# A change to a kernel

A Trainium2 kernel in raw Bass. Each change is traced through the code before it is run; then its result is given, and at the end why.

## The inputs

From the reference program:

~~~python
D_MODEL = 1024
BATCH = 1
SEQ = 512
DEPTH = 1
DEC_BATCH = 8
DEC_SEQ = 8
PAST_LEN = 1024
PAGE_SIZE = 128
N_HEADS = 16
N_KV_HEADS = 2
HEAD_DIM = 64
GROUP = N_HEADS // N_KV_HEADS
WINDOW = 128
ATTN_BLOCK = WINDOW
Q_W = N_HEADS * HEAD_DIM
KV_W = N_KV_HEADS * HEAD_DIM
CONV_DIM = D_MODEL
CONV_WIDTH = 3
IN_SPLITS = (
    Q_W,
    Q_W + KV_W,
    Q_W + 2 * KV_W,
    Q_W + 2 * KV_W + CONV_DIM,
    Q_W + 2 * KV_W + 2 * CONV_DIM,
    Q_W + 2 * KV_W + 3 * CONV_DIM,
    Q_W + 2 * KV_W + 3 * CONV_DIM + D_MODEL,
)
IN_COLS = Q_W + 2 * KV_W + 3 * CONV_DIM + 2 * D_MODEL
N_EXPERTS = 64
TOP_K = 6
N_GROUPS = 8
TOPK_GROUPS = 4
EXPERT_FF = 256
SHARED_FF = 256
ROUTED_SCALE = 2.5
MOE_BLOCK = 128
PLE_DIM = 256
LN_EPS = 1e-5
DN_ALPHA = (2 * DEPTH) ** 0.25
DN_BETA = (8 * DEPTH) ** -0.25
kernel_name = "hybrid_swa_sink_shortconv_moe_deepnorm_step"
~~~

The reference program's inputs, by name, type and shape:

~~~text
x_prompt: float32 [1, 512, 1024]
x_sample: float32 [8, 8, 1024]
p_prompt: float32 [1, 1, 512, 256]
p_sample: float32 [1, 8, 8, 256]
state_win_k: float32 [1, 8, 128, 2, 64]
state_win_v: float32 [1, 8, 128, 2, 64]
state_conv: float32 [1, 8, 2, 1024]
w_in: float32 [1, 1024, 6400]
attn_sinks: float32 [1, 16]
conv_w: float32 [1, 3, 1024]
w_attn_out: float32 [1, 1024, 1024]
w_conv_out: float32 [1, 1024, 1024]
w_o: float32 [1, 1024, 1024]
ln1_g: float32 [1, 1024]
ln1_b: float32 [1, 1024]
w_router: float32 [1, 1024, 64]
router_bias: float32 [1, 64]
w_e_gate: float32 [1, 64, 1024, 256]
w_e_up: float32 [1, 64, 1024, 256]
w_e_down: float32 [1, 64, 256, 1024]
w_s_gate: float32 [1, 1024, 256]
w_s_up: float32 [1, 1024, 256]
w_s_down: float32 [1, 256, 1024]
w_ple_gate: float32 [1, 1024, 1024]
w_ple_proj: float32 [1, 256, 1024]
ln2_g: float32 [1, 1024]
ln2_b: float32 [1, 1024]
~~~

## The kernel

This version passes the check below. Parts that the changes do not touch are left out, as marked.

~~~python
from contextlib import ExitStack
import numpy as np
import concourse.bass as bass
from concourse import mybir
F32 = mybir.dt.float32
F32R = mybir.dt.float32r
BF16 = mybir.dt.bfloat16
I32 = mybir.dt.int32
U32 = mybir.dt.uint32
ALU = mybir.AluOpType
ACT = mybir.ActivationFunctionType
AX = mybir.AxisListType
P = 128
D = 1024
KC = D // P
SEQ, NB_S, S_S = 512, 8, 8
NS = NB_S * S_S
T = SEQ + NS
HALF = T // 2
NT = (T + P - 1) // P
N_HEADS, N_KV, HD = 16, 2, 64
NPAIR_H = N_HEADS // N_KV
WIN = 128
NBLK = SEQ // WIN
KEYS_S = WIN + NS
Q_W, KV_W = N_HEADS * HD, N_KV * HD
PLE = 256
NE, TOPK, NGRP, TOPG = 64, 6, 8, 4
FF = 256
ROUTED_SCALE = 2.5
ALPHA = 2 ** 0.25
LN_EPS = 1e-5
NPE = NE // 2
SLOT = 64
MAXPASS = NPE + T * TOPK // SLOT + 2
BIG = 1e30
PAD_V = 5000.0
COL_K, COL_CB = Q_W, Q_W + 2 * KV_W
COL_CC, COL_CH = COL_CB + D, COL_CB + 2 * D
COL_GA, COL_GC = COL_CB + 3 * D, COL_CB + 4 * D
GW = 256
G_Q, G_GA, G_AO, G_C, G_GC, G_WO, G_PP, G_SG, G_SU, G_PG, G_SD = 1, 5, 9, 13, 25, 33, 37, 38, 39, 40, 44
N_GROUPS_W = 45
def pack_constants():
    neg = -BIG
    ident = np.eye(P, dtype=np.float32)
    q, k = np.arange(P)[:, None] + P, np.arange(2 * P)[None]
    band = (q - k >= 0) & (q - k < WIN)
    first = band & (k >= P)
# ... lines 50 to 61 left out
    iota64 = np.tile(np.arange(64, dtype=np.float32), (P, 1))
    iota128 = np.tile(np.arange(128, dtype=np.float32), (P, 1))
    iota_pass = np.tile(np.arange(MAXPASS, dtype=np.float32), (P, 1))
    side = np.tile((np.arange(NE) % 2 * SLOT).astype(np.float32), (P, 1))
# ... lines 66 to 73 left out
    def __init__(self, base, it=0, per=0):
        self.base = base
        self.v = base + it * per
        self.par = base % 2
        self.half = base // 2 + it * (per // 2)
def decoder_step(nc, x_prompt, x_sample, p_prompt, p_sample, win_k, win_v, conv_state, w_in, sinks,
# ... lines 80 to 83 left out
    with ctx:
        base0 = (nc.sbuf_base + 31) // 32 * 32
        def at(name, shape, dt, off):
            return nc.alloc_sbuf_tensor_at(name, shape, dt, offset=base0 + off)
        def sem(name):
            return ctx.enter_context(nc.semaphore(name))
        o_a, o_c, o_ring = 0, 36864, 73728
# ... lines 91 to 131 left out
        small = [o_h + 22528]
        def sm(name, shape, dt):
            size = {F32: 4, I32: 4, U32: 4, F32R: 4, BF16: 2}[dt] * int(np.prod(shape[1:]))
            t = at(name, shape, dt, small[0])
            small[0] += (size + 31) // 32 * 32
            return t
        ident = sm("ident", [P, P], F32)
# ... lines 139 to 149 left out
        ds = sm("ds", [P, 2, 2], F32)
# ... lines 151 to 161 left out
        tabx = sm("tabx", [P, MAXPASS], U32)
        taby = sm("taby", [P, MAXPASS], U32)
        n_pass = sm("n_pass", [1, NPE], I32)
        cum_pass = sm("cum_pass", [1, NPE], I32)
        stats = at("stats", [P, NT, 4, 6], F32, o_stats)
        proj = ctx.enter_context(nc.psum_tensor("proj", [P, 4, 512], F32))
        att = ctx.enter_context(nc.psum_tensor("att", [P, 4, 512], F32))
        def slot(i):
            return proj[:, 2 * i:2 * i + 2, 0:HALF]
# ... lines 171 to 215 left out
        NTK = NT * TOPK
        hot = at("hot", [P, NTK, NE], F32, 181248)
        picked = at("picked", [P, NTK, NE], F32, 188928)
        tab_a = at("tab_a", [P, TOPK, P], F32, 196608)
        tab_b = at("tab_b", [P, TOPK, MAXPASS], F32, 199680)
        rt = [201792]
        rt_small = [o_a + 30208]
        def rsm(name, shape, dt, pool=rt):
            size = {F32: 4, I32: 4, U32: 4, BF16: 2}[dt] * int(np.prod(shape[1:]))
            t = at(name, shape, dt, pool[0])
            pool[0] += (size + 31) // 32 * 32
            return t
# ... lines 228 to 241 left out
        ebest = rsm("ebest", [P, NT, 8], F32, rt_small)
        eidx = rsm("eidx", [P, NT, 8], U32, rt_small)
        eidx_f = rsm("eidx_f", [P, NT, TOPK], F32, rt_small)
        xg = at("xg", [P, D], F32, 172032)
        xt = at("xt", [P, KC, P], F32, 176128)
        ysb = at("ysb", [P, D], F32, 180224)
        sg = at("sg", [P, FF], F32, 184320)
        g_e = at("g_e", [P, FF], F32, 185344)
        h_e = at("h_e", [P, FF], F32, 186368)
        ht_e = at("ht_e", [P, 2, P], F32, 187392)
        w_exp = [at(f"w_exp{i}", [P, 2, 3 * KC * FF], F32, o) for i, o in enumerate((o_c, o_b))]
        y_buf = [at(f"y_buf{i}", [P, TOPK, D], F32, o) for i, o in enumerate((86016, o_b))]
        g2b2 = at("g2b2", [P, 2, D], F32, 110592)
# ... lines 255 to 257 left out
        nmax = rsm("nmax", [P, NPE], F32)
        npass_i = rsm("npass_i", [P, NPE], I32)
        npass_f = rsm("npass_f", [P, NPE], F32, rt_small)
        cums = [at(f"cums{i}", [P, NPE], F32, o_a + 30208 + 128 * i) for i in range(2)]
        assert rt[0] <= 208640 and rt_small[0] <= o_a + 34816, (rt[0], rt_small[0] - o_a)
        slot_j, col_j = (at(n, [P, NTK], F32, o_a + 34816 + 128 * i)
                                 for i, n in enumerate(("slot_j", "col_j")))
        ssum = at("ssum", [P, NT], F32, o_a + 34816 + 384)
        tab_f = at("tab_f", [P, MAXPASS], F32, o_a + 34816 + 416)
        tab_e = at("tab_e", [P, MAXPASS], F32, o_a + 34816 + 768)
        tab_i = at("tab_i", [P, MAXPASS], I32, o_a + 34816 + 1120)
        tab_s = at("tab_s", [P, MAXPASS], I32, o_a + 34816 + 1472)
        gidx_col = at("gidx_col", [P, 1], U32, o_a + 34816 + 1824)
        sidx_col = at("sidx_col", [P, 1], U32, o_a + 34816 + 1856)
        x2_d = nc.dram_tensor("x2_rows", [T, D], F32)
        y_d = nc.dram_tensor("expert_rows", [T * TOPK, D], F32)
        def tile_bank(t):
            return proj[:, t, :] if t < 4 else att[:, 0, :]
        def pg_bank(t):
            return proj[:, 2 + t, :] if t < 2 else att[:, t - 2, :]
        ld_p, ld_res, ld_rt, ld_ln1, ld_ln2 = (sem(n) for n in ("ld_p", "ld_res", "ld_rt", "ld_ln1", "ld_ln2"))
# ... lines 279 to 286 left out
        pg_ready, pg_read = sem("pg_ready"), sem("pg_read")
        tb_ready, tb_used, routed, res_done = (sem(n) for n in ("tb_ready", "tb_used", "routed", "res_done"))
        sd_ready, sd_read = sem("sd_ready"), sem("sd_read")
        x_zero, gathered, scattered = sem("x_zero"), sem("gathered"), sem("scattered")
        wx = [sem(f"wx{i}") for i in range(2)]
        xtr, xt_a, xt_d = sem("xtr"), sem("xt_a"), sem("xt_d")
        gu_ready, sg_ready, h_ready, htr, ht_ready = (sem(n) for n in ("gu_ready", "sg_ready", "h_ready", "htr", "ht_ready"))
        y_mm, y_a, y_dv = sem("y_mm"), sem("y_a"), sem("y_dv")
# ... lines 295 to 299 left out
        QUADS = [(t, c) for t in range(NT) for c in range(2)]
        CHUNKS_AT = [2, 2, 2, 2, 1, 1, 2, 2, 1, 1]
        def ntok(t):
            return P if t < NT - 1 else NS
        def two(ap):
            return ap.rearrange("p (a n) -> p a n", a=2)
        def row(t, m):
            return t[:, bass.ds(m, 1), :].rearrange("p o n -> p (o n)")
        def halves(g):
            for i in range(2):
                raw, hi, lo = (t[:, g.par, :].rearrange("p (c x n) -> p c x n", c=KC, x=4) for t in (w_raw, w_hi, w_lo))
                yield raw[:, :, i:4:2, :], hi[:, :, 2 * i:2 * i + 2, :], lo[:, :, 2 * i:2 * i + 2, :]
        def split_hi(act, g, used=None, count=None):
            act.wait_ge(w_dma[g.par], (g.half + 1) * 32)
            if used is not None:
                act.wait_ge(used, count)
            elif g.base >= 2:
                act.wait_ge(mm_ready[1], g.v - 1)
            if G_Q <= g.base < G_GA:
                for raw, hi, _ in halves(g):
                    last = nc.scalar.activation(hi, raw, ACT.Copy)
                last.then_inc(hi_done, 1)
            else:
                nc.scalar.activation(w_hi[:, g.par, :], w_raw[:, g.par, :], ACT.Copy).then_inc(hi_done, 1)
        def split_lo(dve, g):
            dve.wait_ge(hi_done, g.v + 1)
            if G_Q <= g.base < G_GA:
                for raw, hi, lo in halves(g):
                    last = nc.vector.tensor_tensor(lo, raw, hi.bitcast(F32), ALU.subtract)
                last.then_inc(w_ready, 1)
            else:
                nc.vector.tensor_tensor(w_lo[:, g.par, :], w_raw[:, g.par, :], w_hi[:, g.par, :].bitcast(F32),
                                        ALU.subtract).then_inc(w_ready, 1)
        def past(e, i):
            e.sem_inc(passed[i], 1)
        def pass_counts(e, p, prev=None):
            return e.value_load(n_pass[0:1, bass.ds(p, 1)], min_val=1, max_val=T // SLOT)
        def total_passes(e):
            return e.value_load(cum_pass[0:1, NPE - 1:NPE], min_val=NPE, max_val=MAXPASS - 1)
        @block.sync
        def _(sp):
            def load(g, w, c0):
                src = w[0].rearrange("(c p) n -> p c n", p=P)[:, :, bass.ds(c0, GW)]
                if g.base >= 2:
                    sp.wait_ge(w_ready, g.v - 1)
                    if not isinstance(g.v, int):
                        past(nc.sync, 4)
                sp.dma_start(w_raw[:, g.par, :].rearrange("p (c n) -> p c n", c=KC),
                             src).then_inc(w_dma[g.par], 32)
            load(Step(0), w_in, COL_K)
            wq = w_in[0][:, 0:Q_W].rearrange("(c p) (h n) -> p c h n", p=P, h=2)
            for j in range(4):
                g = Step(G_Q + j)
                if j:
                    sp.wait_ge(w_ready, g.v - 1)
                for e in range(2):
                    sp.dma_start(w_raw[:, g.par, :].rearrange("p (c h n) -> p c h n", c=KC, h=2)[:, :, e, :],
# ... lines 357 to 361 left out
            with sp.Fori(0, 2) as it:
                for i in range(2):
                    g = Step(G_AO + i, it, 2)
                    sp.wait_ge(w_ready, g.v - 1)
                    past(nc.sync, 4)
                    for e in range(2):
                        sp.dma_start(w_raw[e * HD:(e + 1) * HD, g.par, :].rearrange("p (c n) -> p c n", c=KC),
                                     wao[e][:, :, bass.ds(it * 2 * GW + i * GW, GW)]).then_inc(w_dma[g.par], 16)
            with sp.Fori(0, 2) as it:
                for i in range(6):
# ... lines 372 to 380 left out
            def load_wide(g, w):
                sp.wait_ge(w_ready, g.v - 1)
                sp.dma_start(w_raw[:, g.par, :].rearrange("p (c n) -> p c n", c=2), wide(w)).then_inc(w_dma[g.par], 32)
            load_wide(Step(G_PP), w_pp)
            load(Step(G_SG), w_sg, 0)
            load(Step(G_SU), w_su, 0)
            for j in range(4):
                load(Step(G_PG + j), w_pg, j * GW)
            load_wide(Step(G_SD), w_sd)
            def load_pair(p, i):
                for e in range(2):
                    for k, (w, c) in enumerate(((w_eg, KC), (w_eu, KC), (w_ed, 2))):
                        src = w[0][bass.ds(p * 2 + e, 1)].rearrange("o (p c) n -> p (o c n)", c=c)
                        sp.dma_start(w_exp[i][:, e, k * KC * FF:(k + 1) * KC * FF], src).then_inc(wx[i], 16)
            sp.wait_ge(pg_ready, 4 * NT + 1)
            sp.wait_ge(w_ready, N_GROUPS_W)
            load_pair(0, 0)
            sp.wait_ge(res_done, 1)
            sp.wait_ge(routed, 1)
            load_pair(1, 1)
            with sp.Fori(0, NPE // 2 - 1) as it:
                for i in range(2):
                    done = sp.value_load(cum_pass[0:1, bass.ds(it * 2 + i, 1)], min_val=1, max_val=MAXPASS - 1)
                    sp.wait_ge(y_mm, done)
                    past(nc.sync, 4)
                    load_pair(it * 2 + (2 + i), i)
            k_all = total_passes(sp)
            sp.wait_ge(scattered, k_all * 16 + 16)
            past(nc.sync, 4)
            for t in range(NT):
                w = ntok(t)
                if t >= 2:
                    sp.wait_ge(y_used, t - 1)
                sp.dma_start(y_buf[t % 2][0:w, :, :], y_d[t * P * TOPK:(t * P + w) * TOPK, :]
                             .rearrange("(p j) n -> p j n", j=TOPK)).then_inc(ld_y[t % 2], 16)
            for t in range(NT):
                w = ntok(t)
                sp.wait_ge(y_done, t + 1)
                dst = y_prompt[0, t * P:(t + 1) * P] if t < NT - 1 else y_sample.rearrange("b s n -> (b s) n")
                sp.dma_start(dst, res[0:w, t, :]).then_inc(y_out, 16)
            sp.wait_ge(y_out, NT * 16)
        @block.gpsimd
        def _(pool):
            nc.gpsimd.memset(k_t[:, 0:WIN], 0.0).then_inc(zeroed, 1)
            nc.gpsimd.memset(v_tok[:, 0, :], 0.0).then_inc(zeroed, 1)
            pool.wait_ge(kv_tok_ready, 1)
            pool.dma_start(nk_p[0, 0].rearrange("w g d -> w (g d)"), k_tok[:, 0, :]).then_inc(st_out, 16)
            pool.dma_start(nv_p[0, 0].rearrange("w g d -> w (g d)"), v_tok[:, NT - 1, :]).then_inc(st_out, 16)
            for b in range(NB_S):
                pool.dma_start(nk_s[0, b, WIN - S_S:WIN].rearrange("w g d -> w (g d)"),
                               k_tok[b * S_S:(b + 1) * S_S, 1, :]).then_inc(st_out, 16)
                pool.dma_start(nv_s[0, b, WIN - S_S:WIN].rearrange("w g d -> w (g d)"),
                               v_tok[b * S_S:(b + 1) * S_S, NT, :]).then_inc(st_out, 16)
            pool.wait_ge(cn_out, 1)
            pool.dma_start(nconv_p[0, 0], cn_tok[0:2, :]).then_inc(st_out, 16)
            pool.dma_start(nconv_s[0].rearrange("b j n -> (b j) n"), cn_tok[2:18, :]).then_inc(st_out, 16)
            for g in range(G_SG, N_GROUPS_W):
                pool.wait_ge(w_ready, g)
                pool.wait_ge(hi_done, g + 1)
                nc.gpsimd.tensor_tensor(w_lo[:, g % 2, :], w_raw[:, g % 2, :], w_hi[:, g % 2, :].bitcast(F32),
                                        ALU.subtract).then_inc(w_ready, 1)
            pool.wait_ge(sd_ready, 2 * NT)
            pool.dma_start(g2b2[:, 0, :], ln2_g[0].partition_broadcast(P)).then_inc(scattered, 16)
            nc.gpsimd.memset(xg[:, :], 0.0).then_inc(x_zero, 1)
            pool.wait_ge(routed, 1)
            pool.wait_ge(x2_out, 16 * NT)
            pool.wait_ge(x_zero, 1)
            def gather(k):
                nc.gpsimd.tensor_copy(gidx_col[:, :], tabx[:, bass.ds(k, 1)])
                pool.drain()
                pool.indirect_dma_start(out=xg[:, :], out_offset=None, in_=x2_d[:, :],
                                        in_offset=bass.IndirectOffsetOnAxis(ap=gidx_col[:, 0:1], axis=0),
                                        bounds_check=T - 1, oob_is_err=False).then_inc(gathered, 16)
            gather(0)
            k_all = total_passes(pool)
            with pool.Fori(0, k_all) as k:
                pool.wait_ge(xtr, k + 1)
                past(nc.gpsimd, 3)
                gather(k + 1)
                pool.wait_ge(y_a, k + 2)
                pool.wait_ge(y_dv, k + 2)
                past(nc.gpsimd, 3)
                nc.gpsimd.tensor_copy(sidx_col[:, :], taby[:, bass.ds(k, 1)])
                pool.drain()
                pool.indirect_dma_start(out=y_d[:, :], out_offset=bass.IndirectOffsetOnAxis(ap=sidx_col[:, 0:1], axis=0),
                                        in_=ysb[:, :], in_offset=None, bounds_check=T * TOPK - 1,
                                        oob_is_err=False).then_inc(scattered, 16)
            pool.wait_ge(scattered, k_all * 16 + 16)
            past(nc.gpsimd, 3)
            pool.wait_ge(gathered, k_all * 16 + 16)
            past(nc.gpsimd, 3)
            pool.wait_ge(st_out, (2 + 2 * NB_S + 2) * 16)
            pool.wait_ge(win_out, 32)
        @block.scalar
        def _(act):
            act.dma_start(ident[:, :], const1[:, 0:P]).then_inc(ld_x, 16)
            act.dma_start(x_tok[:, 0:NT - 1, :], xp).then_inc(ld_x, 16)
            act.dma_start(x_tok[0:NS, NT - 1, :], xs).then_inc(ld_x, 16)
# ... lines 479 to 483 left out
            act.dma_start(sel16[:, :], const1[:, C1_W - 16:C1_W]).then_inc(ld_sink, 16)
            act.dma_start(sink16[:, :], sinks[0].partition_broadcast(P)).then_inc(ld_sink, 16)
            act.dma_start(cache_k[:, :, :], win_k[0].rearrange("b w g d -> w b (g d)")).then_inc(ld_ck, 16)
            act.dma_start(cache_v[:, :, :], win_v[0].rearrange("b w g d -> w b (g d)")).then_inc(ld_cv, 16)
# ... lines 488 to 491 left out
            for n, (t, c) in enumerate(QUADS):
                act.wait_ge(tr_x, n + 1)
                w = ntok(t)
                nc.scalar.activation(h_hi[:, 4 * c:4 * c + 4, t * P:t * P + w],
                                     att[:, n % 4, :].rearrange("p (c n) -> p c n", c=4)[:, :, 0:w],
                                     ACT.Copy).then_inc(x_hi, 1)
            split_hi(act, Step(0))
            split_hi(act, Step(1))
            act.wait_ge(mm_ready[0], 1)
            nc.scalar.activation(two(k_t[:, WIN:]), slot(0), ACT.Copy).then_inc(mm_free[0], 1)
            for j in range(4):
                split_hi(act, Step(G_Q + 1 + j))
                act.wait_ge(mm_ready[0], j + 2)
                nc.scalar.activation(two(q_t[:, 2 * j, :]), slot(0), ACT.Copy, scale=HD ** -0.5).then_inc(mm_free[0], 1)
                if j == 0:
                    act.wait_ge(tr_kv, 1)
                    nc.scalar.activation(cache_kt[:, :, :].rearrange("p (a b) n -> p a (b n)", a=2), att[:, 2:4, :],
                                         ACT.Copy).then_inc(ckt_ready, 1)
            act.wait_ge(s_sub, 1)
            nc.scalar.activation(s_s[:, :, :], s_s[:, :, :], ACT.Exp)
# ... lines 512 to 598 left out
            for t in range(NT):
                w = ntok(t)
                act.wait_ge(p_tr, t + 1)
                nc.scalar.activation(pt_hi[:, :, t * P:t * P + w],
                                     att[:, 1 + t % 3, 0:2 * P].rearrange("p (c n) -> p c n", c=2)[:, :, 0:w],
                                     ACT.Copy).then_inc(p_hi, 1)
            act.wait_ge(ld_rt, 48)
            nc.scalar.activation(rw_hi[:, :, :], rw_raw[:, :, :], ACT.Copy).then_inc(rw_h, 1)
            for r0, r1, t0, t1 in ((0, P, 0, NT - 1), (0, NS, NT - 1, NT)):
                act.wait_ge(var_ready, 1)
# ... lines 609 to 611 left out
            for n, (t, c) in enumerate(QUADS):
                w = ntok(t)
                act.wait_ge(pp_ready, n + 1)
                nc.scalar.activation(ppo[0:w, t, c * 512:(c + 1) * 512], proj[0:w, n % 4, :], ACT.Copy).then_inc(pp_read, 1)
            split_hi(act, Step(G_SU), pp_ready, 2 * NT)
            for n, (t, c) in enumerate(QUADS):
                w = ntok(t)
                act.wait_ge(x2_tr, n + 1)
                nc.scalar.activation(xt_hi[:, 4 * c:4 * c + 4, t * P:t * P + w],
                                     att[:, n % 4, :].rearrange("p (c n) -> p c n", c=4)[:, :, 0:w],
                                     ACT.Copy).then_inc(x2_hi, 1)
            for t in range(NT):
                w = ntok(t)
                act.dma_start(x2_d[t * P:t * P + w, :], res[0:w, t, :]).then_inc(x2_out, 16)
            act.wait_ge(rt_ready, 1)
            logits = att[:, 3, 0:NT * NE].rearrange("p (t n) -> p t n", t=NT)
            nc.scalar.activation(scores[:, 0:NT - 1, :], logits[:, 0:NT - 1, :], ACT.Sigmoid)
            nc.scalar.activation(scores[0:NS, NT - 1, :], logits[0:NS, NT - 1, :], ACT.Sigmoid).then_inc(sc_ready, 1)
            for m in range(2):
                act.wait_ge(su_ready, m + 1)
                if m == 0:
                    act.wait_ge(pp_ready, 2 * NT)
                nc.scalar.activation(two(hs_f[:, m, :]), (proj, att)[m][:, 0:2, 0:HALF], ACT.Sigmoid).then_inc(ss_ready, 1)
            split_hi(act, Step(G_PG), su_ready, 2)
            with act.Fori(0, 2) as it:
                for h in range(2):
                    split_hi(act, Step(G_PG + h + 1, it, 2), pg_ready, (it * 2 + h) * NT + 1)
                    for t in range(NT):
# ... lines 640 to 642 left out
                        nc.scalar.activation(sgo[0:w, t, bass.ds((it * 2 + h) * GW, GW)], pg_bank(t)[0:w, 0:GW],
                                             ACT.Sigmoid).then_inc(pg_read, 1)
            act.wait_ge(hs_ready, 2)
            nc.scalar.activation(hs_hi[:, :, :], hs_f[:, :, :], ACT.Copy).then_inc(hs_hd, 1)
            act.wait_ge(sd_ready, 2 * NT)
            act.dma_start(g2b2[:, 1, :], ln2_b[0].partition_broadcast(P)).then_inc(ld_ln2, 16)
            def xt_half(k):
                act.wait_ge(xtr, k + 1)
                nc.scalar.activation(xt[:, 0:4, :].rearrange("p c n -> p (c n)"), proj[:, 0, :], ACT.Copy).then_inc(xt_a, 1)
            xt_half(0)
            act.wait_ge(routed, 1)
            k_all = total_passes(act)
            with act.Fori(0, k_all) as k:
                act.wait_ge(gu_ready, k + 1)
                nc.scalar.activation(sg[:, :], att[:, 0, 0:FF], ACT.Sigmoid).then_inc(sg_ready, 1)
                xt_half(k + 1)
                act.wait_ge(htr, k + 1)
                nc.scalar.activation(ht_e[:, :, :].rearrange("p c n -> p (c n)"), att[:, 1, 0:FF], ACT.Copy).then_inc(ht_ready, 1)
                act.wait_ge(y_mm, k + 1)
                act.wait_ge(scattered, k * 16 + 16)
                nc.scalar.activation(ysb[:, 0:512], proj[:, 2, :], ACT.Copy).then_inc(y_a, 1)
            for t in range(NT):
                w = ntok(t)
                act.wait_ge(var_ready, 2 + t)
                nc.scalar.activation(rstd[0:w, t:t + 1], mv[0:w, t, 1:2], ACT.Sqrt, bias=eps[0:w, :]).then_inc(std_ready, 1)
        @block.tensor
        def _(pe):
# ... lines 670 to 690 left out
            def group(g, src_hi, src_lo):
                for i in range(2):
                    for c in range(KC):
                        chunk(g, i, c, src_hi, src_lo)
# ... lines 695 to 742 left out
                    def pv(mb):
                        pe.wait_ge(pt_read, u0 + 4 * mb + 4 + 1)
                        pe.wait_ge(o_lo, b0 + mb + 1)
                        for c in range(2):
                            for e in range(2):
                                r = slice(e * HD, (e + 1) * HD)
                                last = nc.tensor.matmul(att[r, 3, :], v_blk[h][:, c, r],
                                                        p_t[:, c, e, :, :].rearrange("p m q -> p (m q)"),
                                                        start=(c == 0), stop=(c == 1))
                        last.then_inc(pv_ready, 1)
# ... lines 753 to 816 left out
            def tile_products(g, t, x_hi_, x_lo_, out):
                w = ntok(t)
                whi, wlo = (m[:, g.par, :].rearrange("p (c n) -> p c n", c=KC) for m in (w_hi, w_lo))
                for c in range(KC):
                    for n, (x, v) in enumerate(((x_hi_, whi), (x_hi_, wlo), (x_lo_, whi))):
                        last = nc.tensor.matmul(out, x[:, c, t * P:t * P + w], v[:, c, :],
                                                start=(c == 0 and n == 0), stop=(c == KC - 1 and n == 2))
                return last
            def wide_products(g, t, half, x_hi_, x_lo_, out):
                w = ntok(t)
                whi, wlo = (m[:, g.par, :].rearrange("p (c n) -> p c n", c=2) for m in (w_hi, w_lo))
                for c in range(2):
                    for n, (x, v) in enumerate(((x_hi_, whi), (x_hi_, wlo), (x_lo_, whi))):
                        last = nc.tensor.matmul(out, x[:, c, t * P:t * P + w], v[:, c, half * 512:(half + 1) * 512],
                                                start=(c == 0 and n == 0), stop=(c == 1 and n == 2))
                return last
# ... lines 833 to 913 left out
            def table(it, j, start, stop):
                pe.wait_ge(tb_ready, it * TOPK + j + 1)
                nc.tensor.matmul(att[:, 3, 0:MAXPASS], tab_a[:, j, :], tab_b[:, j, :],
                                 start=start, stop=stop).then_inc(tb_used, 1)
# ... lines 918 to 928 left out
            for n, (t, c) in enumerate(QUADS):
                w = ntok(t)
                if n >= 4:
                    pe.wait_ge(sd_read, n - 3)
                wide_products(Step(G_SD), t, c, hs_hi, hs_lo, proj[0:w, n % 4, :]).then_inc(sd_ready, 1)
            pe.wait_ge(sd_read, 2 * NT)
            def turn(k):
                pe.wait_ge(gathered, k * 16 + 16)
                for c in range(KC):
                    last = nc.tensor.transpose(proj[:, c // 4, c % 4 * P:(c % 4 + 1) * P], xg[:, c:D:KC], ident[:, :])
                last.then_inc(xtr, 1)
            pe.wait_ge(routed, 1)
            turn(0)
            count = pe.alloc_register("pass_count")
            pe.reg_mov(count, 0)
            with pe.Fori(0, NPE // 2) as it:
                for i in range(2):
                    n_of_pair = pass_counts(pe, it * 2 + i)
                    gate_up = [w_exp[i][:, e, 0:2 * KC * FF].rearrange("p (k c n) -> p c k n", k=2, c=KC) for e in range(2)]
                    down = [w_exp[i][:, e, 2 * KC * FF:].rearrange("p (c n) -> p c n", c=2) for e in range(2)]
                    pe.wait_ge(wx[i], it * 96 + 96)
                    past(nc.tensor, 1)
                    with pe.Fori(0, n_of_pair):
                        k = pe.snap(count, min_val=0, max_val=MAXPASS - 2)
                        pe.wait_ge(xt_a, k + 1)
                        pe.wait_ge(xt_d, k + 1)
                        for c in range(KC):
                            for e in range(2):
                                last = nc.tensor.matmul(att[e * SLOT:(e + 1) * SLOT, 0, :], xt[:, c, e * SLOT:(e + 1) * SLOT],
                                                        gate_up[e][:, c, :, :], start=(c == 0), stop=(c == KC - 1))
                        last.then_inc(gu_ready, 1)
                        turn(k + 1)
                        pe.wait_ge(h_ready, k + 1)
                        for c in range(2):
                            last = nc.tensor.transpose(att[:, 1, c * P:(c + 1) * P], h_e[:, c:FF:2], ident[:, :])
                        last.then_inc(htr, 1)
                        pe.wait_ge(ht_ready, k + 1)
                        pe.wait_ge(y_a, k + 1)
                        pe.wait_ge(y_dv, k + 1)
                        for c in range(2):
                            for half in range(2):
                                for e in range(2):
                                    last = nc.tensor.matmul(proj[e * SLOT:(e + 1) * SLOT, 2 + half, :],
                                                            ht_e[:, c, e * SLOT:(e + 1) * SLOT],
                                                            down[e][:, c, half * 512:(half + 1) * 512],
                                                            start=(c == 0), stop=(c == 1))
                        last.then_inc(y_mm, 1)
                        pe.reg_add(count, count, 1)
        @block.vector
        def _(dve):
# ... lines 979 to 1195 left out
            def normalise(t, gb):
                w = ntok(t)
                nc.vector.tensor_scalar(res[0:w, t, :], res[0:w, t, :], mv[0:w, t, 0:1], rstd[0:w, t:t + 1],
                                        ALU.subtract, ALU.mult)
                dve.drain()
                nc.vector.tensor_tensor(res[0:w, t, :], res[0:w, t, :], gb[0:w, 0, :], ALU.mult)
                dve.drain()
                return nc.vector.tensor_tensor(res[0:w, t, :], res[0:w, t, :], gb[0:w, 1, :], ALU.add)
# ... lines 1204 to 1269 left out
            def shared_act(m):
                dve.wait_ge(ss_ready, m + 1)
                ps = (proj, att)[m]
                nc.vector.tensor_tensor(two(hs_f[:, m, :]), ps[:, 0:2, 0:HALF], two(hs_f[:, m, :]), ALU.mult)
                dve.drain()
                nc.vector.tensor_tensor(two(hs_f[:, m, :]), ps[:, 2:4, 0:HALF], two(hs_f[:, m, :]), ALU.mult).then_inc(hs_ready, 1)
            def pick(dst, per_expert):
                for t in range(NT):
                    js = slice(t * TOPK, (t + 1) * TOPK)
                    nc.vector.tensor_tensor(picked[:, js, :], hot[:, js, :],
                                            per_expert[:, t, :].unsqueeze(1).to_broadcast([P, TOPK, NE]), ALU.mult)
                dve.drain()
                nc.vector.reduce_sum(dst, picked[:, :, :], AX.X)
                dve.drain()
# ... lines 1284 to 1305 left out
            dve.drain()
            nc.vector.tensor_scalar(npass_f[:, :], npass_i[:, :], 1.0, None, ALU.max)
            dve.drain()
            nc.vector.tensor_copy(n_pass[:, :], npass_f[0:1, :])
            cur = npass_f
            for s in range(5):
                nxt = cums[s % 2]
                nc.vector.tensor_copy(nxt[:, 0:1 << s], cur[:, 0:1 << s])
                nc.vector.tensor_tensor(nxt[:, 1 << s:], cur[:, 1 << s:], cur[:, 0:NPE - (1 << s)], ALU.add)
                dve.drain()
                cur = nxt
            nc.vector.tensor_copy(cum_pass[:, :], cur[0:1, :])
            nc.vector.tensor_tensor(base64[:, :], cur[:, :], npass_f[:, :], ALU.subtract)
            col_i = col_map[:, :, :].bitcast(I32)
            nc.vector.tensor_scalar(col_i, rank_i[:, :, :], 6, None, ALU.arith_shift_right)
# ... lines 1321 to 1333 left out
            with dve.Fori(0, NT) as it:
                for j in range(TOPK):
# ... lines 1336 to 1338 left out
                    nc.vector.tensor_scalar(tab_b[:, j, :], iota_pass, col_j[:, bass.ds(n, 1)], val[:, bass.ds(n, 1)],
                                            ALU.is_equal, ALU.mult).then_inc(tb_ready, 1)
            dve.wait_ge(tb_used, NTK + TOPK)
            nc.vector.tensor_scalar(tab_e[:, :], att[:, 3, 0:MAXPASS], 0.0, PAD_V, ALU.is_equal, ALU.mult)
            dve.drain()
# ... lines 1344 to 1362 left out
            for n, (t, c) in enumerate(QUADS):
                w = ntok(t)
                dve.wait_ge(sd_ready, n + 1)
                if n == 0:
                    dve.drain()
                r = res[0:w, t, c * 512:(c + 1) * 512]
                nc.vector.tensor_tensor(r, r, proj[0:w, n % 4, :], ALU.add).then_inc(sd_read, 1)
            def xt_half(k):
                dve.wait_ge(xtr, k + 1)
                nc.vector.tensor_copy(xt[:, 4:8, :].rearrange("p c n -> p (c n)"), proj[:, 1, :]).then_inc(xt_d, 1)
            xt_half(0)
            k_all = total_passes(dve)
            with dve.Fori(0, k_all) as k:
                dve.wait_ge(sg_ready, k + 1)
                nc.vector.tensor_tensor(g_e[:, :], sg[:, :], att[:, 0, 0:FF], ALU.mult)
                dve.drain()
                nc.vector.tensor_tensor(h_e[:, :], g_e[:, :], att[:, 0, FF:2 * FF], ALU.mult).then_inc(h_ready, 1)
                xt_half(k + 1)
                dve.wait_ge(y_mm, k + 1)
                dve.wait_ge(scattered, k * 16 + 16)
                nc.vector.tensor_copy(ysb[:, 512:D], proj[:, 3, :]).then_inc(y_dv, 1)
            def finish(t):
                w = ntok(t)
                dve.wait_ge(std_ready, 3 + t)
                nc.vector.reciprocal(rstd[0:w, t:t + 1], rstd[0:w, t:t + 1])
                dve.drain()
                normalise(t, g2b2).then_inc(y_done, 1)
            dve.wait_ge(ld_ln2, 16)
            for t in range(NT):
                w = ntok(t)
                dve.wait_ge(ld_y[t % 2], 16 * (t // 2 + 1))
# ... lines 1394 to 1407 left out
_INS = ["x_prompt", "x_sample", "p_prompt", "p_sample", "state_win_k", "state_win_v", "state_conv", "w_in", "attn_sinks",
        "conv_w", "w_attn_out", "w_conv_out", "w_o", "ln1_g", "ln1_b", "w_router", "router_bias", "w_e_gate", "w_e_up",
        "w_e_down", "w_s_gate", "w_s_up", "w_s_down", "w_ple_gate", "w_ple_proj", "ln2_g", "ln2_b"]
_OUTS = [(1, SEQ, D), (NB_S, S_S, D), (1, 1, WIN, N_KV, HD), (1, 1, WIN, N_KV, HD), (1, 1, 2, D),
         (1, NB_S, WIN, N_KV, HD), (1, NB_S, WIN, N_KV, HD), (1, NB_S, 2, D)]
def kernel(**inputs):
# ... lines 1414 to 1419 left out
    for name, a in data:
        arrays[f"in_{name}_dram"] = a
        args.append(nc.dram_tensor(f"in_{name}_dram", a.shape, mybir.dt.from_np(a.dtype), kind="ExternalInput").ap())
    for i, shape in enumerate(_OUTS):
        args.append(nc.dram_tensor(f"out_{i}_dram", shape, F32, kind="ExternalOutput").ap())
# ... lines 1425 to 1428 left out
~~~

## The check

Each version is built for the chip and then run in the instruction-level simulator with its race detector on. The run must end, and the outputs must be finite and agree with the reference within bounds. A version can fail by a data race, a semaphore race, a deadlock, NaN or inf, wrong values, a read of memory that it has not written, or a refusal by the build. The simulator fills memory that was never written with NaN and refuses most reads of bytes that still belong to an earlier tile.

## Change 1, to the kernel above

~~~diff
--- before.py
+++ after.py
@@ -32,7 +32,7 @@
 LN_EPS = 1e-5
 NPE = NE // 2
 SLOT = 64
-MAXPASS = NPE + T * TOPK // SLOT + 2
+MAXPASS = NPE + T * TOPK // SLOT + 4
 BIG = 1e30
 PAD_V = 5000.0
 COL_K, COL_CB = Q_W, Q_W + 2 * KV_W
@@ -163,6 +163,7 @@
         taby = sm("taby", [P, MAXPASS], U32)
         n_pass = sm("n_pass", [1, NPE], I32)
         cum_pass = sm("cum_pass", [1, NPE], I32)
+        half_all = sm("half_all", [1, 1], I32)
         stats = at("stats", [P, NT, 4, 6], F32, o_stats)
         proj = ctx.enter_context(nc.psum_tensor("proj", [P, 4, 512], F32))
         att = ctx.enter_context(nc.psum_tensor("att", [P, 4, 512], F32))
@@ -218,7 +219,7 @@
         picked = at("picked", [P, NTK, NE], F32, 188928)
         tab_a = at("tab_a", [P, TOPK, P], F32, 196608)
         tab_b = at("tab_b", [P, TOPK, MAXPASS], F32, 199680)
-        rt = [201792]
+        rt = [201856]
         rt_small = [o_a + 30208]
         def rsm(name, shape, dt, pool=rt):
             size = {F32: 4, I32: 4, U32: 4, BF16: 2}[dt] * int(np.prod(shape[1:]))
@@ -242,13 +243,13 @@
         ebest = rsm("ebest", [P, NT, 8], F32, rt_small)
         eidx = rsm("eidx", [P, NT, 8], U32, rt_small)
         eidx_f = rsm("eidx_f", [P, NT, TOPK], F32, rt_small)
-        xg = at("xg", [P, D], F32, 172032)
-        xt = at("xt", [P, KC, P], F32, 176128)
-        ysb = at("ysb", [P, D], F32, 180224)
-        sg = at("sg", [P, FF], F32, 184320)
-        g_e = at("g_e", [P, FF], F32, 185344)
-        h_e = at("h_e", [P, FF], F32, 186368)
-        ht_e = at("ht_e", [P, 2, P], F32, 187392)
+        xg = at("xg", [P, P, KC], F32, 172032)
+        xt = at("xt", [P, KC, P], F32, 180224)
+        ysb = [at(f"ysb{i}", [P, D], F32, 184320 + 4096 * i) for i in range(2)]
+        sg = at("sg", [P, FF], F32, 192512)
+        g_e = at("g_e", [P, FF], F32, 193536)
+        h_e = at("h_e", [P, FF], F32, 194560)
+        ht_e = at("ht_e", [P, 2, P], F32, 195584)
         w_exp = [at(f"w_exp{i}", [P, 2, 3 * KC * FF], F32, o) for i, o in enumerate((o_c, o_b))]
         y_buf = [at(f"y_buf{i}", [P, TOPK, D], F32, o) for i, o in enumerate((86016, o_b))]
         g2b2 = at("g2b2", [P, 2, D], F32, 110592)
@@ -263,12 +264,10 @@
         slot_j, col_j = (at(n, [P, NTK], F32, o_a + 34816 + 128 * i)
                                  for i, n in enumerate(("slot_j", "col_j")))
         ssum = at("ssum", [P, NT], F32, o_a + 34816 + 384)
-        tab_f = at("tab_f", [P, MAXPASS], F32, o_a + 34816 + 416)
-        tab_e = at("tab_e", [P, MAXPASS], F32, o_a + 34816 + 768)
-        tab_i = at("tab_i", [P, MAXPASS], I32, o_a + 34816 + 1120)
-        tab_s = at("tab_s", [P, MAXPASS], I32, o_a + 34816 + 1472)
-        gidx_col = at("gidx_col", [P, 1], U32, o_a + 34816 + 1824)
-        sidx_col = at("sidx_col", [P, 1], U32, o_a + 34816 + 1856)
+        tab_f, tab_e = (at(n, [P, MAXPASS], F32, o_a + 34816 + 416 + 384 * i) for i, n in enumerate(("tab_f", "tab_e")))
+        tab_i, tab_s = (at(n, [P, MAXPASS], I32, o_a + 34816 + 1184 + 384 * i) for i, n in enumerate(("tab_i", "tab_s")))
+        gidx_col = [at(f"gidx_col{i}", [P, 1], U32, o_a + 34816 + 256 + 32 * i) for i in range(2)]
+        sidx_col = [at(f"sidx_col{i}", [P, 1], U32, o_a + 34816 + 320 + 32 * i) for i in range(2)]
         x2_d = nc.dram_tensor("x2_rows", [T, D], F32)
         y_d = nc.dram_tensor("expert_rows", [T * TOPK, D], F32)
         def tile_bank(t):
@@ -287,8 +286,9 @@
         pg_ready, pg_read = sem("pg_ready"), sem("pg_read")
         tb_ready, tb_used, routed, res_done = (sem(n) for n in ("tb_ready", "tb_used", "routed", "res_done"))
         sd_ready, sd_read = sem("sd_ready"), sem("sd_read")
-        x_zero, gathered, scattered = sem("x_zero"), sem("gathered"), sem("scattered")
-        wx = [sem(f"wx{i}") for i in range(2)]
+        x_zero, gathered, idx_ready = sem("x_zero"), sem("gathered"), sem("idx_ready")
+        scattered = [sem(f"scattered{i}") for i in range(2)]
+        w_exp_in = [sem(f"w_exp_in{i}") for i in range(3)]
         xtr, xt_a, xt_d = sem("xtr"), sem("xt_a"), sem("xt_d")
         gu_ready, sg_ready, h_ready, htr, ht_ready = (sem(n) for n in ("gu_ready", "sg_ready", "h_ready", "htr", "ht_ready"))
         y_mm, y_a, y_dv = sem("y_mm"), sem("y_a"), sem("y_dv")
@@ -334,8 +334,8 @@
             e.sem_inc(passed[i], 1)
         def pass_counts(e, p, prev=None):
             return e.value_load(n_pass[0:1, bass.ds(p, 1)], min_val=1, max_val=T // SLOT)
-        def total_passes(e):
-            return e.value_load(cum_pass[0:1, NPE - 1:NPE], min_val=NPE, max_val=MAXPASS - 1)
+        def half_passes(e):
+            return e.value_load(half_all[0:1, 0:1], min_val=NPE // 2, max_val=MAXPASS // 2 - 1)
         @block.sync
         def _(sp):
             def load(g, w, c0):
@@ -387,26 +387,38 @@
             for j in range(4):
                 load(Step(G_PG + j), w_pg, j * GW)
             load_wide(Step(G_SD), w_sd)
-            def load_pair(p, i):
-                for e in range(2):
-                    for k, (w, c) in enumerate(((w_eg, KC), (w_eu, KC), (w_ed, 2))):
-                        src = w[0][bass.ds(p * 2 + e, 1)].rearrange("o (p c) n -> p (o c n)", c=c)
-                        sp.dma_start(w_exp[i][:, e, k * KC * FF:(k + 1) * KC * FF], src).then_inc(wx[i], 16)
+            def load_part(p, i, n, first=False):
+                k, e = ((0, 0), (1, 0), (0, 1), (1, 1), (2, 0), (2, 1))[n]
+                w, c = ((w_eg, KC), (w_eu, KC), (w_ed, 2))[k]
+                if not (first and n < 3):
+                    sp.wait_ge(w_exp_in[n % 3], p * 32 + 16 * (n // 3))
+                    if not isinstance(p, int):
+                        past(nc.sync, 4)
+                src = w[0][bass.ds(p * 2 + e, 1)].rearrange("o (r c) n -> r (o c n)", c=c)
+                sp.dma_start(w_exp[i][:, e, k * KC * FF:(k + 1) * KC * FF], src).then_inc(w_exp_in[n % 3], 16)
             sp.wait_ge(pg_ready, 4 * NT + 1)
             sp.wait_ge(w_ready, N_GROUPS_W)
-            load_pair(0, 0)
+            for n in range(6):
+                load_part(0, 0, n, first=True)
             sp.wait_ge(res_done, 1)
             sp.wait_ge(routed, 1)
-            load_pair(1, 1)
+            for n in range(6):
+                load_part(1, 1, n)
             with sp.Fori(0, NPE // 2 - 1) as it:
                 for i in range(2):
                     done = sp.value_load(cum_pass[0:1, bass.ds(it * 2 + i, 1)], min_val=1, max_val=MAXPASS - 1)
+                    sp.wait_ge(gu_ready, done)
+                    past(nc.sync, 4)
+                    for n in range(4):
+                        load_part(it * 2 + (2 + i), i, n)
                     sp.wait_ge(y_mm, done)
                     past(nc.sync, 4)
-                    load_pair(it * 2 + (2 + i), i)
-            k_all = total_passes(sp)
-            sp.wait_ge(scattered, k_all * 16 + 16)
-            past(nc.sync, 4)
+                    for n in range(4, 6):
+                        load_part(it * 2 + (2 + i), i, n)
+            k_half = half_passes(sp)
+            for i in range(2):
+                sp.wait_ge(scattered[i], k_half * 16 + 16)
+                past(nc.sync, 4)
             for t in range(NT):
                 w = ntok(t)
                 if t >= 2:
@@ -440,34 +452,42 @@
                 nc.gpsimd.tensor_tensor(w_lo[:, g % 2, :], w_raw[:, g % 2, :], w_hi[:, g % 2, :].bitcast(F32),
                                         ALU.subtract).then_inc(w_ready, 1)
             pool.wait_ge(sd_ready, 2 * NT)
-            pool.dma_start(g2b2[:, 0, :], ln2_g[0].partition_broadcast(P)).then_inc(scattered, 16)
-            nc.gpsimd.memset(xg[:, :], 0.0).then_inc(x_zero, 1)
+            pool.dma_start(g2b2[:, 0, :], ln2_g[0].partition_broadcast(P)).then_inc(scattered[0], 16)
+            pool.dma_start(g2b2[:, 1, :], ln2_b[0].partition_broadcast(P)).then_inc(scattered[1], 16)
+            nc.gpsimd.memset(xg[:, :, :], 0.0).then_inc(x_zero, 1)
             pool.wait_ge(routed, 1)
             pool.wait_ge(x2_out, 16 * NT)
             pool.wait_ge(x_zero, 1)
-            def gather(k):
-                nc.gpsimd.tensor_copy(gidx_col[:, :], tabx[:, bass.ds(k, 1)])
-                pool.drain()
-                pool.indirect_dma_start(out=xg[:, :], out_offset=None, in_=x2_d[:, :],
-                                        in_offset=bass.IndirectOffsetOnAxis(ap=gidx_col[:, 0:1], axis=0),
+            def gather(k, i, n):
+                nc.gpsimd.tensor_copy(gidx_col[i][:, :], tabx[:, bass.ds(k, 1)]).then_inc(idx_ready, 1)
+                pool.wait_ge(idx_ready, n)
+                past(nc.gpsimd, 3)
+                pool.indirect_dma_start(out=xg[:, :, :].rearrange("p q c -> p (q c)"), out_offset=None, in_=x2_d[:, :],
+                                        in_offset=bass.IndirectOffsetOnAxis(ap=gidx_col[i][:, 0:1], axis=0),
                                         bounds_check=T - 1, oob_is_err=False).then_inc(gathered, 16)
-            gather(0)
-            k_all = total_passes(pool)
-            with pool.Fori(0, k_all) as k:
-                pool.wait_ge(xtr, k + 1)
+            gather(0, 0, 1)
+            pool.wait_ge(xtr, 1)
+            gather(1, 1, 2)
+            k_half = half_passes(pool)
+            with pool.Fori(0, k_half) as it:
+                for i in range(2):
+                    k = it * 2 + i
+                    pool.wait_ge(xtr, k + 2)
+                    past(nc.gpsimd, 3)
+                    gather(k + 2, i, k * 2 + 3)
+                    pool.wait_ge(y_a, k + 2)
+                    pool.wait_ge(y_dv, k + 2)
+                    past(nc.gpsimd, 3)
+                    nc.gpsimd.tensor_copy(sidx_col[i][:, :], taby[:, bass.ds(k, 1)]).then_inc(idx_ready, 1)
+                    pool.wait_ge(idx_ready, k * 2 + 4)
+                    past(nc.gpsimd, 3)
+                    pool.indirect_dma_start(out=y_d[:, :], out_offset=bass.IndirectOffsetOnAxis(ap=sidx_col[i][:, 0:1], axis=0),
+                                            in_=ysb[i][:, :], in_offset=None, bounds_check=T * TOPK - 1,
+                                            oob_is_err=False).then_inc(scattered[i], 16)
+            for i in range(2):
+                pool.wait_ge(scattered[i], k_half * 16 + 16)
                 past(nc.gpsimd, 3)
-                gather(k + 1)
-                pool.wait_ge(y_a, k + 2)
-                pool.wait_ge(y_dv, k + 2)
-                past(nc.gpsimd, 3)
-                nc.gpsimd.tensor_copy(sidx_col[:, :], taby[:, bass.ds(k, 1)])
-                pool.drain()
-                pool.indirect_dma_start(out=y_d[:, :], out_offset=bass.IndirectOffsetOnAxis(ap=sidx_col[:, 0:1], axis=0),
-                                        in_=ysb[:, :], in_offset=None, bounds_check=T * TOPK - 1,
-                                        oob_is_err=False).then_inc(scattered, 16)
-            pool.wait_ge(scattered, k_all * 16 + 16)
-            past(nc.gpsimd, 3)
-            pool.wait_ge(gathered, k_all * 16 + 16)
+            pool.wait_ge(gathered, k_half * 32 + 32)
             past(nc.gpsimd, 3)
             pool.wait_ge(st_out, (2 + 2 * NB_S + 2) * 16)
             pool.wait_ge(win_out, 32)
@@ -644,23 +664,23 @@
                                              ACT.Sigmoid).then_inc(pg_read, 1)
             act.wait_ge(hs_ready, 2)
             nc.scalar.activation(hs_hi[:, :, :], hs_f[:, :, :], ACT.Copy).then_inc(hs_hd, 1)
-            act.wait_ge(sd_ready, 2 * NT)
-            act.dma_start(g2b2[:, 1, :], ln2_b[0].partition_broadcast(P)).then_inc(ld_ln2, 16)
             def xt_half(k):
                 act.wait_ge(xtr, k + 1)
                 nc.scalar.activation(xt[:, 0:4, :].rearrange("p c n -> p (c n)"), proj[:, 0, :], ACT.Copy).then_inc(xt_a, 1)
             xt_half(0)
             act.wait_ge(routed, 1)
-            k_all = total_passes(act)
-            with act.Fori(0, k_all) as k:
-                act.wait_ge(gu_ready, k + 1)
-                nc.scalar.activation(sg[:, :], att[:, 0, 0:FF], ACT.Sigmoid).then_inc(sg_ready, 1)
-                xt_half(k + 1)
-                act.wait_ge(htr, k + 1)
-                nc.scalar.activation(ht_e[:, :, :].rearrange("p c n -> p (c n)"), att[:, 1, 0:FF], ACT.Copy).then_inc(ht_ready, 1)
-                act.wait_ge(y_mm, k + 1)
-                act.wait_ge(scattered, k * 16 + 16)
-                nc.scalar.activation(ysb[:, 0:512], proj[:, 2, :], ACT.Copy).then_inc(y_a, 1)
+            k_half = half_passes(act)
+            with act.Fori(0, k_half) as it:
+                for i in range(2):
+                    k = it * 2 + i
+                    act.wait_ge(gu_ready, k + 1)
+                    nc.scalar.activation(sg[:, :], att[:, 0, 0:FF], ACT.Sigmoid).then_inc(sg_ready, 1)
+                    xt_half(k + 1)
+                    act.wait_ge(htr, k + 1)
+                    nc.scalar.activation(ht_e[:, :, :].rearrange("p c n -> p (c n)"), att[:, 1, 0:FF], ACT.Copy).then_inc(ht_ready, 1)
+                    act.wait_ge(y_mm, k + 1)
+                    act.wait_ge(scattered[i], it * 16 + 16)
+                    nc.scalar.activation(ysb[i][:, 0:512], proj[:, 2, :], ACT.Copy).then_inc(y_a, 1)
             for t in range(NT):
                 w = ntok(t)
                 act.wait_ge(var_ready, 2 + t)
@@ -935,7 +955,7 @@
             def turn(k):
                 pe.wait_ge(gathered, k * 16 + 16)
                 for c in range(KC):
-                    last = nc.tensor.transpose(proj[:, c // 4, c % 4 * P:(c % 4 + 1) * P], xg[:, c:D:KC], ident[:, :])
+                    last = nc.tensor.transpose(proj[:, c // 4, c % 4 * P:(c % 4 + 1) * P], xg[:, :, c], ident[:, :])
                 last.then_inc(xtr, 1)
             pe.wait_ge(routed, 1)
             turn(0)
@@ -946,10 +966,11 @@
                     n_of_pair = pass_counts(pe, it * 2 + i)
                     gate_up = [w_exp[i][:, e, 0:2 * KC * FF].rearrange("p (k c n) -> p c k n", k=2, c=KC) for e in range(2)]
                     down = [w_exp[i][:, e, 2 * KC * FF:].rearrange("p (c n) -> p c n", c=2) for e in range(2)]
-                    pe.wait_ge(wx[i], it * 96 + 96)
+                    for n in range(3):
+                        pe.wait_ge(w_exp_in[n], (it * 2 + i) * 32 + (32 if n == 0 else 16))
                     past(nc.tensor, 1)
                     with pe.Fori(0, n_of_pair):
-                        k = pe.snap(count, min_val=0, max_val=MAXPASS - 2)
+                        k = pe.snap(count, min_val=0, max_val=MAXPASS - 3)
                         pe.wait_ge(xt_a, k + 1)
                         pe.wait_ge(xt_d, k + 1)
                         for c in range(KC):
@@ -962,6 +983,8 @@
                         for c in range(2):
                             last = nc.tensor.transpose(att[:, 1, c * P:(c + 1) * P], h_e[:, c:FF:2], ident[:, :])
                         last.then_inc(htr, 1)
+                        for n in range(1, 3):
+                            pe.wait_ge(w_exp_in[n], (it * 2 + i) * 32 + 32)
                         pe.wait_ge(ht_ready, k + 1)
                         pe.wait_ge(y_a, k + 1)
                         pe.wait_ge(y_dv, k + 1)
@@ -1306,7 +1329,6 @@
             dve.drain()
             nc.vector.tensor_scalar(npass_f[:, :], npass_i[:, :], 1.0, None, ALU.max)
             dve.drain()
-            nc.vector.tensor_copy(n_pass[:, :], npass_f[0:1, :])
             cur = npass_f
             for s in range(5):
                 nxt = cums[s % 2]
@@ -1314,7 +1336,19 @@
                 nc.vector.tensor_tensor(nxt[:, 1 << s:], cur[:, 1 << s:], cur[:, 0:NPE - (1 << s)], ALU.add)
                 dve.drain()
                 cur = nxt
-            nc.vector.tensor_copy(cum_pass[:, :], cur[0:1, :])
+            nc.vector.tensor_copy(npass_i[:, :], cur[:, :])
+            dve.drain()
+            nc.vector.tensor_scalar(npass_i[:, :], npass_i[:, :], 1, None, ALU.bitwise_and)
+            dve.drain()
+            nc.vector.tensor_copy(nmax[:, :], npass_i[:, :])
+            dve.drain()
+            nc.vector.tensor_copy(n_pass[:, 0:NPE - 1], npass_f[0:1, 0:NPE - 1])
+            nc.vector.tensor_tensor(n_pass[:, NPE - 1:NPE], npass_f[0:1, NPE - 1:NPE], nmax[0:1, NPE - 1:NPE], ALU.add)
+            nc.vector.tensor_copy(cum_pass[:, 0:NPE - 1], cur[0:1, 0:NPE - 1])
+            nc.vector.tensor_tensor(nmax[0:1, 0:1], cur[0:1, NPE - 1:NPE], nmax[0:1, NPE - 1:NPE], ALU.add)
+            dve.drain()
+            nc.vector.tensor_copy(cum_pass[:, NPE - 1:NPE], nmax[0:1, 0:1])
+            nc.vector.tensor_scalar(half_all[:, :], nmax[0:1, 0:1], 0.5, None, ALU.mult)
             nc.vector.tensor_tensor(base64[:, :], cur[:, :], npass_f[:, :], ALU.subtract)
             col_i = col_map[:, :, :].bitcast(I32)
             nc.vector.tensor_scalar(col_i, rank_i[:, :, :], 6, None, ALU.arith_shift_right)
@@ -1371,23 +1405,24 @@
                 dve.wait_ge(xtr, k + 1)
                 nc.vector.tensor_copy(xt[:, 4:8, :].rearrange("p c n -> p (c n)"), proj[:, 1, :]).then_inc(xt_d, 1)
             xt_half(0)
-            k_all = total_passes(dve)
-            with dve.Fori(0, k_all) as k:
-                dve.wait_ge(sg_ready, k + 1)
-                nc.vector.tensor_tensor(g_e[:, :], sg[:, :], att[:, 0, 0:FF], ALU.mult)
-                dve.drain()
-                nc.vector.tensor_tensor(h_e[:, :], g_e[:, :], att[:, 0, FF:2 * FF], ALU.mult).then_inc(h_ready, 1)
-                xt_half(k + 1)
-                dve.wait_ge(y_mm, k + 1)
-                dve.wait_ge(scattered, k * 16 + 16)
-                nc.vector.tensor_copy(ysb[:, 512:D], proj[:, 3, :]).then_inc(y_dv, 1)
+            k_half = half_passes(dve)
+            with dve.Fori(0, k_half) as it:
+                for i in range(2):
+                    k = it * 2 + i
+                    dve.wait_ge(sg_ready, k + 1)
+                    nc.vector.tensor_tensor(g_e[:, :], sg[:, :], att[:, 0, 0:FF], ALU.mult)
+                    dve.drain()
+                    nc.vector.tensor_tensor(h_e[:, :], g_e[:, :], att[:, 0, FF:2 * FF], ALU.mult).then_inc(h_ready, 1)
+                    xt_half(k + 1)
+                    dve.wait_ge(y_mm, k + 1)
+                    dve.wait_ge(scattered[i], it * 16 + 16)
+                    nc.vector.tensor_copy(ysb[i][:, 512:D], proj[:, 3, :]).then_inc(y_dv, 1)
             def finish(t):
                 w = ntok(t)
                 dve.wait_ge(std_ready, 3 + t)
                 nc.vector.reciprocal(rstd[0:w, t:t + 1], rstd[0:w, t:t + 1])
                 dve.drain()
                 normalise(t, g2b2).then_inc(y_done, 1)
-            dve.wait_ge(ld_ln2, 16)
             for t in range(NT):
                 w = ntok(t)
                 dve.wait_ge(ld_y[t % 2], 16 * (t // 2 + 1))
~~~

### Trace

1. Hunks in order.
- `MAXPASS` goes from 88 to 90 (32+54+4), widening `tabx`, `taby`, `tab_b`, `tab_*`.
- `half_all` [1,1] I32 is new; `rt` starts 64 bytes later.
- `xg` becomes [P,P,KC]; `xt`, `sg`, `g_e`, `h_e`, `ht_e` move; `ysb` gets two buffers.
- `tab_e/i/s`, `gidx_col[2]`, `sidx_col[2]` are re-placed.
- Semaphores: `idx_ready`, `scattered[2]`, `w_exp_in[3]`; `wx` goes.
- `half_passes` replaces `total_passes`.
- Sync: `load_part`, six parts per pair, with gate/up reloaded on `gu_ready` and down on `y_mm`.
- Pool: both `g2b2` loads, gather two ahead, alternating scatters.
- Act and vector: loops unrolled by two; the `ld_ln2` load and its wait go.
- PE: `xg[:, :, c]`, new weight waits.
- Vector: the pass total is made even.

2. Space. `tab_b` takes 6·90·4 = 2160 bytes: 199680 to 201840, below the new `rt` start 201856. `xg` covers 172032–176128, `xt` 180224–184320, `ysb` 184320–192512, `sg` to 193536, `g_e` to 194560, `h_e` to 195584, `ht_e` to 196608, where `tab_a` begins. No overlap among the pass-loop buffers. At `o_a+34816`: `slot_j` and `col_j` end by 248, `gidx_col` 256–320, `sidx_col` 320–384, `ssum` 384–404, `tab_f` 416–776, `tab_e` 800–1160, `tab_i` 1184–1544, `tab_s` 1568–1928, inside the 2048 left before `o_c`. The `rt` and `sm` totals depend on lines left out; growth is 64 bytes in `rt` and a few 32-byte steps in `sm`.

3. Do the moved buffers meet live routing data? `hot` is 181248–188928 and `picked` 188928–196608; `xt`, `ysb`, `sg`, `g_e`, `h_e`, `ht_e` lie across them. The first writer is `xt_half(0)`, after `xtr` 1, and PE runs `pe.wait_ge(routed, 1)` before `turn(0)`. The printed routing work that uses `hot` and `picked` feeds the tables that `routed` announces. `xg` keeps its address, and with it the early memset.

4. The even total. Suppose `cur[31]` = 61. It is copied to `npass_i`, ANDed with 1, copied to `nmax`: parity 1. `n_pass[31]` is `npass_f[31]`+1, `nmax[0]` becomes 62, `cum_pass[31]` 62 and `half_all` 31. Drains stand between each write and its reader; the pair `n_pass` add and `nmax[0:1, 0:1]` write touch columns 31 and 0. With `cur[31]` = 60, parity 0 and half 30. The I32 AND with immediate 1 is a bit-pattern operation, which the Trainium skill (DVE scalar operands and raw-bit mode) gives as exact. `base64` still uses `cur` and `npass_f`, so table columns do not shift.

5. What does the extra pass compute? Column 61 holds no entries; `tab_e` turns a zero sum into `PAD_V` 5000, which gives `tabx` 624, beyond T-1 = 575, and `taby` 3744, beyond 3455. The gather leaves `xg` at its earlier finite rows and the scatter drops all rows. Pair 31's weights remain in slot 1, since reloads cover pairs 2 to 31 only. Bounds: at most 86 passes by the count, half at most 43, cap 44; the highest column is `k + 2` = 89 at the cap, inside 90. The `pass_counts` cap of 9 would be exceeded only if the last pair already needed 9 passes with odd parity, which means nearly every token on one expert.

6. Pool counts. `gather(0,0,1)` and `gather(1,1,2)` leave `idx_ready` at 2. Loop k=0: gather waits 3, scatter waits 4; k=1: 5 and 6; k=60: 123 and 124. They match `k * 2 + 3` and `k * 2 + 4`. Gathers total 2h+2, so the final `k_half * 32 + 32` is exact. `xtr` totals 1+2h, and the last pool wait is 2h+1. The waits replace drains with the copy's own completion.

7. Can the gathers deadlock or overwrite `xg`? Pass k's `turn(k + 1)` needs `gathered` ≥ 16(k+2), which gather k+1 supplies: before the loop for k=0, in pool trip k-1 later. Gather k+2 waits `xtr` ≥ k+2, posted after `turn(k+1)` read `xg`. That wait also means gather k+1 had landed, so one gather is in flight and `gidx_col[i]` from gather k is free.

8. Scatter buffers. Act and vector in trip `it` wait `scattered[i]` ≥ 16·it+16. At it=0 that is the `g2b2` load; scatter 0 comes only after `y_a` ≥ 2 and `y_dv` ≥ 2, hence after both waits. At it=1, i=0, 32 means scatter 0 finished before `ysb[0]` is rewritten. `sidx_col[i]` is rewritten after `y_a` ≥ k+2, hence behind the same wait. The offset of one in `y_a`/`y_dv` has its first increment in lines left out. Each `scattered[i]` has one DMA in flight.

9. Does anything order scatter k and k+1 to `y_d`? Scatter 1 waits `y_a` ≥ 3, not `scattered[0]`; formerly both shared one chain. The Trainium skill (DMA page) states that DMAs on one queue are not ordered in completion. The destination is `y_d[:, :]`, but indices are the `taby` rows, one row per token and choice, and pads are out of bounds. So the bytes written are disjoint, and duplicates do not arise. Only a check that takes the full access pattern as written would object; no printed line settles that. The reader on sync waits both semaphores at `k_half * 16 + 16`.

10. Is `g2b2[:, 1, :]` ordered before `normalise` without `ld_ln2`? Vector at it=0, i=1 waits `scattered[1]` ≥ 16, and only that load can provide it. Half 0 is covered by `scattered[0]`. The writer moved from act to pool but still follows `sd_ready` 2·NT, the condition half 0 already had.

11. Weight semaphores. Parts 0,3 are on sem 0, parts 1,4 on sem 1, parts 2,5 on sem 2; parts 0–3 are gate/up, 4–5 down. PE for pair p waits 32p+32 on sem 0 and 32p+16 on sems 1 and 2, exactly parts 0–3. Before the down matmuls it waits 32p+32 on sems 1 and 2. `load_part` waits `p * 32 + 16 * (n // 3)` before issue: p=0, n=3 waits 16; p=1, n=0 waits 32; p=2, n=4 waits 80. All earlier parts on that semaphore have then landed, so no mixed counts.

12. Is a weight slot overwritten early? `done` is cumulative through pair it·2+i, the last user of slot i. `gu_ready` ≥ done means its gate/up products finished; parts 4 and 5 wait `y_mm` ≥ done. For it=14, i=1, the pair read is 29 and the load is pair 31. Needed loads do not wait on later PE work, so no cycle forms. The first fill keeps its guards, including `res_done` and `routed` before slot 1.

13. Rest of the pass loop. `xt_half(k + 1)` follows `xtr` k+2, issued after pass k's gate/up matmuls; matmuls complete in program order by the Trainium skill (TensorE page). `proj` banks 0–1 are refilled only after `xt_a`, `xt_d` ≥ k+1, banks 2–3 after `y_a`, `y_dv` ≥ k+1. `xg[:, :, c]` is the same stride-8 column as `c:D:KC`. Register-valued waits on sync and pool before new DMAs carry `past`.

14. Forecast. No certain fault was found. The riskiest new access is the pair of overlapping scatters to `y_d`, closed for actual bytes by the unique `taby` rows and the two final `scattered[i]` waits; a conservative race check and the hidden space totals remain. The version is expected to pass.

Verdict before the run: it passes the check (chance of passing: 70 in 100).

### Result

The version passed the check.

## Why change 1 passed

A near version failed with a semaphore race:

~~~text
SemaphoreRace: SP (I-397) waits for semaphore $206 w_gu0 >= 16, which can be met by SP (I-394) (incremented it to 16) and also by SP (I-395) (incremented it to 32): on hardware the wait may pass after either.
~~~

From that version to this one:

~~~diff
--- before.py
+++ after.py
@@ -289,6 +289,5 @@
         x_zero, gathered, idx_ready = sem("x_zero"), sem("gathered"), sem("idx_ready")
         scattered = [sem(f"scattered{i}") for i in range(2)]
-        w_gu = [sem(f"w_gu{i}") for i in range(2)]
-        w_dn = [sem(f"w_dn{i}") for i in range(2)]
+        w_exp_in = [sem(f"w_exp_in{i}") for i in range(3)]
         xtr, xt_a, xt_d = sem("xtr"), sem("xt_a"), sem("xt_d")
         gu_ready, sg_ready, h_ready, htr, ht_ready = (sem(n) for n in ("gu_ready", "sg_ready", "h_ready", "htr", "ht_ready"))
@@ -389,31 +388,21 @@
                 load(Step(G_PG + j), w_pg, j * GW)
             load_wide(Step(G_SD), w_sd)
-            def load_part(p, i, k, e):
+            def load_part(p, i, n, first=False):
+                k, e = ((0, 0), (1, 0), (0, 1), (1, 1), (2, 0), (2, 1))[n]
                 w, c = ((w_eg, KC), (w_eu, KC), (w_ed, 2))[k]
+                if not (first and n < 3):
+                    sp.wait_ge(w_exp_in[n % 3], p * 32 + 16 * (n // 3))
+                    if not isinstance(p, int):
+                        past(nc.sync, 4)
                 src = w[0][bass.ds(p * 2 + e, 1)].rearrange("o (r c) n -> r (o c n)", c=c)
-                sp.dma_start(w_exp[i][:, e, k * KC * FF:(k + 1) * KC * FF], src).then_inc((w_gu[i], w_gu[i], w_dn[i])[k], 16)
-            def load_gate_up(p, i, turn):
-                for n, (k, e) in enumerate(((0, 0), (1, 0), (0, 1), (1, 1))):
-                    if n < 2:
-                        if turn is not None:
-                            sp.wait_ge(w_dn[1 - i], turn * 32 + 16 * n + 16)
-                            past(nc.sync, 4)
-                    else:
-                        sp.wait_ge(w_gu[i], (0 if turn is None else turn * 64 + 64 * 1) + 16 * (n - 1))
-                        past(nc.sync, 4)
-                    load_part(p, i, k, e)
-            def load_down(p, i, turn):
-                for e in range(2):
-                    sp.wait_ge(w_gu[i], (0 if turn is None else turn * 64 + 64) + 48 + 16 * e)
-                    past(nc.sync, 4)
-                    load_part(p, i, 2, e)
+                sp.dma_start(w_exp[i][:, e, k * KC * FF:(k + 1) * KC * FF], src).then_inc(w_exp_in[n % 3], 16)
             sp.wait_ge(pg_ready, 4 * NT + 1)
             sp.wait_ge(w_ready, N_GROUPS_W)
-            load_gate_up(0, 0, None)
-            load_down(0, 0, None)
+            for n in range(6):
+                load_part(0, 0, n, first=True)
             sp.wait_ge(res_done, 1)
             sp.wait_ge(routed, 1)
-            load_gate_up(1, 1, None)
-            load_down(1, 1, None)
+            for n in range(6):
+                load_part(1, 1, n)
             with sp.Fori(0, NPE // 2 - 1) as it:
                 for i in range(2):
@@ -421,8 +410,10 @@
                     sp.wait_ge(gu_ready, done)
                     past(nc.sync, 4)
-                    load_gate_up(it * 2 + (2 + i), i, it + i)
+                    for n in range(4):
+                        load_part(it * 2 + (2 + i), i, n)
                     sp.wait_ge(y_mm, done)
                     past(nc.sync, 4)
-                    load_down(it * 2 + (2 + i), i, it)
+                    for n in range(4, 6):
+                        load_part(it * 2 + (2 + i), i, n)
             k_half = half_passes(sp)
             for i in range(2):
@@ -976,5 +967,6 @@
                     gate_up = [w_exp[i][:, e, 0:2 * KC * FF].rearrange("p (k c n) -> p c k n", k=2, c=KC) for e in range(2)]
                     down = [w_exp[i][:, e, 2 * KC * FF:].rearrange("p (c n) -> p c n", c=2) for e in range(2)]
-                    pe.wait_ge(w_gu[i], it * 64 + 64)
+                    for n in range(3):
+                        pe.wait_ge(w_exp_in[n], (it * 2 + i) * 32 + (32 if n == 0 else 16))
                     past(nc.tensor, 1)
                     with pe.Fori(0, n_of_pair):
@@ -992,5 +984,6 @@
                             last = nc.tensor.transpose(att[:, 1, c * P:(c + 1) * P], h_e[:, c:FF:2], ident[:, :])
                         last.then_inc(htr, 1)
-                        pe.wait_ge(w_dn[i], it * 32 + 32)
+                        for n in range(1, 3):
+                            pe.wait_ge(w_exp_in[n], (it * 2 + i) * 32 + 32)
                         pe.wait_ge(ht_ready, k + 1)
                         pe.wait_ge(y_a, k + 1)
~~~

The place most easily broken is the count of weight DMAs. Six loads per pair now share three semaphores, two per semaphore, and several are in flight at once.

`sp.wait_ge(w_exp_in[n % 3], p * 32 + 16 * (n // 3))` keeps it right. Before a part is issued, every earlier increment on its semaphore has landed: p=0, n=3 waits 16 on semaphore 0; p=1, n=0 waits 32; p=1, n=3 waits 48. So at most one DMA per semaphore is outstanding and each value has one possible source. The first three parts skip the wait because each is first on its semaphore.

The near version issued its first two gate/up loads, both on `w_gu[0]`, with `turn` None and so without a wait. It then waited `w_gu[i]` for `16 * (n - 1)`, which is 16 at n=2. Either load could supply that 16. The message says so: the wait for `w_gu0 >= 16` can be met by I-394 and also by I-395.

The rule comes from the message. The DMA page gives the chip-side reason: two DMAs in flight on one semaphore mix their engine increments, so a threshold can pass before the intended data has landed.

The trace in hindsight. The forecast was right. Step 11 decided it: its values 16, 32 and 80 recount correctly, and its "no mixed counts" is what the near version lacked. 

The pass settles for the simulator the scatter doubt of step 9, the hidden space totals of step 2, and the I32 AND of step 4 as built.

Step 3 rested partly on unprinted routing lines, step 8 on the unprinted first increment of `y_a` and `y_dv`, and step 9 on unprinted `taby` construction. Step 5's case of nine passes in the last pair with odd parity is not run.

To carry over. When DMA loads are split into parts that share semaphores, list the increments in flight on each semaphore at every wait, the first fill included, and check that only one set of DMAs can reach the threshold.
